# A change to a kernel

A Trainium2 kernel in Tile. Each change is traced through the code before it is run; then its result is given, and at the end why.

## The inputs

From the reference program:

~~~python
D_MODEL = 1024
BATCH = 1
SEQ = 512
DEPTH = 2
CHUNK = 64
D_RWKV = D_MODEL // 2
HEAD_SIZE = 64
N_HEADS = D_RWKV // HEAD_SIZE
D_DECAY_LORA = max(32, int(round(1.8 * D_MODEL ** 0.5 / 32)) * 32)
D_AAA_LORA = max(32, int(round(1.8 * D_MODEL ** 0.5 / 32)) * 32)
D_MV_LORA = max(32, int(round(0.7 * D_MODEL ** 0.5 / 32)) * 32)
D_GATE_LORA = max(32, int(round(0.6 * D_MODEL ** 0.8 / 32)) * 32)
D_POOL = D_MODEL // 2
POOL_WINDOWS = (2, 4, 8, 16)
N_POOL_GROUPS = len(POOL_WINDOWS)
POOL_GROUP = D_POOL // N_POOL_GROUPS
D_FF = ((8 * D_MODEL // 3 + 255) // 256) * 256
N_SHIFT = 3 * D_RWKV + D_DECAY_LORA + D_AAA_LORA + D_GATE_LORA
N_IN = N_SHIFT + D_POOL + 2 * D_MODEL
N_MOD = 6 * D_MODEL
EPS_RMS = 1e-6
EPS_GN = 64e-5
kernel_name = "hybrid_rwkv7_multipool_adaln_trunk"
_drawn_inputs = setup_inputs
def setup_inputs(seed: int = 0) -> dict:
    key = jax.random.key(seed)
    ks = iter(jax.random.split(key, 32))
    f32 = jnp.float32
    def nrm(shape, s):
        return jax.random.normal(next(ks), shape, f32) * s
    def uni(shape, lo, hi):
        return jax.random.uniform(next(ks), shape, f32, lo, hi)
    L, Lv = DEPTH, DEPTH - 1
    return {
        "x": nrm((BATCH, SEQ, D_MODEL), 1.0),
        "c": nrm((BATCH, D_MODEL), 1.0),
        "ada_w": nrm((L, D_MODEL, N_MOD), 0.5 * D_MODEL ** -0.5),
        "ada_b": nrm((L, N_MOD), 0.1),
        "norm1_g": 1.0 + nrm((L, D_MODEL), 0.1),
        "w_in": nrm((L, D_MODEL, N_IN), D_MODEL ** -0.5),
        "v_down": nrm((Lv, D_MODEL, D_MV_LORA), D_MODEL ** -0.5),
        "mu_shift": uni((L, N_SHIFT), 0.0, 1.0),
        "mu_v": uni((Lv, D_MV_LORA), 0.0, 1.0),
        "w0": uni((L, D_RWKV), -6.0, -1.0),
        "w_up": nrm((L, D_DECAY_LORA, D_RWKV), 0.5 * D_DECAY_LORA ** -0.5),
        "a0": nrm((L, D_RWKV), 0.1),
        "a_up": nrm((L, D_AAA_LORA, D_RWKV), 0.5 * D_AAA_LORA ** -0.5),
        "v0": nrm((Lv, D_RWKV), 0.1),
        "v_up": nrm((Lv, D_MV_LORA, D_RWKV), 0.5 * D_MV_LORA ** -0.5),
        "g_up": nrm((L, D_GATE_LORA, D_RWKV), D_GATE_LORA ** -0.5),
        "k_k": 0.85 + nrm((L, D_RWKV), 0.05),
        "k_a": 1.0 + nrm((L, D_RWKV), 0.05),
        "r_k": nrm((L, N_HEADS, HEAD_SIZE), 0.1),
        "lnx_g": 1.0 + nrm((L, D_RWKV), 0.1),
        "lnx_b": nrm((L, D_RWKV), 0.02),
        "pool_w": nrm((L, N_POOL_GROUPS, POOL_GROUP, POOL_GROUP), POOL_GROUP ** -0.5),
        "pool_scale": 1.0 + nrm((L, D_POOL), 0.1),
        "proj_a": nrm((L, D_RWKV, D_MODEL), D_RWKV ** -0.5),
        "proj_b": nrm((L, D_POOL, D_MODEL), D_POOL ** -0.5),
        "w_out": nrm((L, D_MODEL, D_MODEL), D_MODEL ** -0.5),
        "norm2_g": 1.0 + nrm((L, D_MODEL), 0.1),
        "w_gu": nrm((L, D_MODEL, 2 * D_FF), D_MODEL ** -0.5),
        "w_down": nrm((L, D_FF, D_MODEL), D_FF ** -0.5),
        "final_g": 1.0 + nrm((D_MODEL,), 0.1),
    }
def setup_inputs(seed=0):
    import zlib
    import numpy as np
    out = dict(_drawn_inputs(seed))
    spreads = {}
    factors = {'v_down': 2.925,
     'mu_v': 6.544,
     'w_up': 8.0,
     'a0': 8.0,
     'v0': 8.0,
     'v_up': 2.981,
     'k_k': 5.308,
     'k_a': 5.143,
     'lnx_g': 4.264,
     'lnx_b': 8.0}
    for name, (base, spread) in spreads.items():
        noise = np.random.default_rng([zlib.crc32(name.encode()), seed]).standard_normal(out[name].shape)
        drawn = base * np.exp(spread * noise) if base else spread * noise
        out[name] = __import__('jax').numpy.asarray(drawn.astype(out[name].dtype))
    for name, factor in factors.items():
        out[name] = (out[name] * factor).astype(out[name].dtype)
    return out
~~~

## The kernel

This version passes the check below. Parts that the changes do not touch are left out, as marked.

~~~python
import itertools
import math
from contextlib import ExitStack
import numpy as np
import concourse.bacc as bacc
import concourse.bass as bass
import concourse.tile as tile
from concourse import mybir
from concourse.bass_utils import run_bass_kernel_spmd
F32 = mybir.dt.float32
F32R = mybir.dt.float32r
AF = mybir.ActivationFunctionType
ALU = mybir.AluOpType
PSUM = bass.MemoryType.PSUM
DRAM = bass.MemoryType.DRAM
P = 128
D = 1024
S = 512
L = 2
KC = D // P
FF = 2816
FC = FF // P
NJ = 4
C = 64
NC_ = S // C
N_SHIFT = 1824
N_POOL = 512
WINDOWS = (2, 4, 8, 16)
PAD = 16
DECAY = math.exp(-0.5)
EPS_RMS = 1e-6
EPS_GN = 64e-5
O_R, O_K, O_V, O_WL, O_GL = 0, 512, 1024, 1536, 1664
LORA, GL, GV, POOL0, KRV0, GATE0 = 0, 1, 2, 3, 7, 19
N_CH = 35
COLS = {}
def _layout():
    at = 0
    for l in range(L):
        for name, n in (
            ("ada_b", 48), ("norm1_g", 8), ("mu", 15), ("w0", 4), ("a0", 4), ("v0", 4),
            ("k_k", 4), ("k_a", 4), ("r_k", 4), ("lnx_g", 4), ("lnx_b", 4),
            ("pool_scale", 4), ("norm2_g", 8),
        ):
            COLS[name, l] = at
            at += n
    COLS["final_g"] = at
    return at + 8
N_COLS = _layout()
PARS = [(0, slice(0, C), slice(C, P)), (1, slice(C, P), slice(0, C))]
SOME = (1, 1)
NORM = (16, 4)
EARLY = (5, 6, 4, 4)
HEAD = (2, 3, 0)
SLOT = (
    (5, 0, 1), (1, 0, 1), (1, 0, 0), (3, 0, 0), (3, 0, 0),
    (2, 0, 0), (3, 0, 1), (0, 1, 0), (0, 1, 0), (6, 1, 0),
)
SOLVE = (51, 2)
CHAIN = (1, 2, 1, 1)
ALL = slice(0, S)
HALVES = (slice(0, S // 2), slice(S // 2, S))
CST = {"ident": (0, 128), "block": (128, 128), "mask": (256, 128), "reset": (384, 512), "count": (896, 64)}
N_CST = 960
def constants():
    cst = np.zeros((P, N_CST), np.float32)
    p = np.arange(P)
    cst[:, 0:128] = np.eye(P)
    cst[:, 128:256] = (p[:, None] // C) == (p[None, :] // C)
    s, t = (p % C)[:, None], np.arange(C)[None, :]
    cst[:, 256:320] = s < t
    cst[:, 320:384] = s <= t
    cst[:, 384:896] = (np.arange(S) % C != 0)[None, :]
    for g, w in enumerate(WINDOWS):
        cst[:, 896 + 16 * g : 912 + 16 * g] = (1.0 / np.minimum(np.arange(1, 17), w))[None, :]
    return cst
class Trunk:
    def __init__(self, ctx, tc, a, out):
        self.ctx, self.tc, self.nc, self.a, self.out = ctx, tc, tc.nc, a, out
        self.pinned, self.last = False, None
        nc = self.nc
        pool = lambda **k: ctx.enter_context(self.pool(**k))
        self.const = pool(name="const", bufs=1)
        self.wraw = pool(name="wraw", bufs=4)
        self.whl = pool(name="whl", bufs=2)
        self.hp = pool(name="hp", bufs=1)
        self.psum = pool(name="psum", bufs=4, space=PSUM)
        self.dram = pool(name="dram", bufs=1, space=DRAM)
        self.cst = self.const.tile([P, N_CST], F32, name="cst")
        self.cols = self.const.tile([P, N_COLS], F32, name="cols")
        self.ones = self.const.tile([P, P], F32, name="ones")
        self.blockr = self.const.tile([P, P], F32R, name="blockr")
        self.mean = self.const.tile([P, 1], F32, name="mean")
        self.eps = self.const.tile([P, 2], F32, name="eps")
        self.mods = [self.const.tile([P, 48], F32, name=f"mods{l}") for l in range(L)]
        self.gsc = [self.const.tile([P, 16], F32, name=f"gsc{l}") for l in range(L)]
        self.omm = [self.const.tile([P, 15], F32, name=f"omm{l}") for l in range(L)]
        self.omka = [self.const.tile([P, 4], F32, name=f"omka{l}") for l in range(L)]
        self.xs = [self.dram.tile([P, S], F32, name=f"xs{k}") for k in range(KC)]
        self.vf = [self.dram.tile([P, S], F32, name=f"vf{j}") for j in range(NJ)]
    def pool(self, **k):
        if "space" in k:
            return self.tc.tile_pool(**k)
        return self.tc.tile_pool(reuse_waits="tile", **k)
    def c(self, name):
        at, n = CST[name]
        return self.cst[:, at : at + n]
    def col(self, key, i, rows=slice(0, P)):
        at = COLS[key] + i
        return self.cols[rows, at : at + 1]
    def acc(self):
        return self.psum.tile([P, S], F32, tag="acc", name="acc")
    def m(self):
        return self.psum.tile([P, S], F32, tag="m", name="m")
    def weights(self, src, engine=None, pool=None):
        nc = self.nc
        raw = self.wraw.tile([P, 1024], F32, tag="raw", name="raw")
        nc.sync.dma_start(raw, src)
        hi = (pool or self.whl).tile([P, 1024], F32R, tag="whi", name="whi")
        lo = (pool or self.whl).tile([P, 1024], F32R, tag="wlo", name="wlo")
        nc.scalar.copy(hi, raw)
        (engine or nc.vector).tensor_tensor(lo, raw, hi.bitcast(F32), ALU.subtract)
        return hi, lo
    def weights_in(self, l, i, engine=None, pool=None):
        if i != GV:
            return self.weights(self.a["w_in"][l, i], engine, pool)
        nc = self.nc
        raw = self.wraw.tile([P, 1024], F32, tag="raw", name="raw")
        nc.sync.dma_start(raw, self.a["w_in"][l, i])
        both = (pool or self.whl).tile([P, 1024], F32R, tag="whi", name="whi")
        cut = lambda t, at: t.rearrange("p (k n) -> p k n", n=P)[:, :, at : at + C]
        nc.scalar.copy(cut(both, 0), cut(raw, 0))
        (engine or nc.vector).tensor_tensor(cut(both, C), cut(raw, C), cut(both, 0).bitcast(F32), ALU.subtract)
        return both, None
    def mm(self, *args, transpose=False, **k):
        tensor = self.nc.tensor
        i = (tensor.transpose if transpose else tensor.matmul)(*args, **k).ins
        if self.pinned and self.last:
            order = mybir.DependencyInfo(mybir.DependencyClass.NoSync, mybir.DependencyReason.DATA)
            self.tc.add_manual_dep(i, self.last.name, order, reason="order")
        self.last = i
    def block(self, ps, w, i, hi, lo, start, stop):
        if w[1] is None:
            passes = [(ps, P, hi), (ps[0:C], C, lo)]
            for n, (o, m, x) in enumerate(passes if start else passes[::-1]):
                self.mm(o, w[0][:, i * P : i * P + m], x, start=start and n == 0, stop=stop and n == 1)
            return
        wh, wl = w[0][:, i * P : (i + 1) * P], w[1][:, i * P : (i + 1) * P]
        self.mm(ps, wh, hi, start=start, stop=False)
        self.mm(ps, wh, lo, start=False, stop=False)
        self.mm(ps, wl, hi, start=False, stop=stop)
    def split(self, hi, lo, x, engine=None):
        nc = self.nc
        nc.scalar.copy(hi, x)
        (engine or nc.vector).tensor_tensor(lo, x, hi.bitcast(F32), ALU.subtract)
    def rows(self, l, i, pool=None):
        raw = (pool or self.wraw).tile([P, 1024], F32, tag="raw", name="raw")
        self.nc.sync.dma_start(raw, self.a["ada"][l, i])
        return raw
    def modulation(self, l, which, raws=None):
        nc = self.nc
        b = COLS["ada_b", l]
        for i in which:
            raw = raws[i] if raws else self.rows(l, i)
            nc.vector.tensor_tensor_reduce(
                out=raw, in0=raw, in1=self.cact, scale=1.0, scalar=self.cols[:, b + i : b + i + 1],
                op0=ALU.mult, op1=ALU.add, accum_out=self.mods[l][:, i : i + 1],
            )
    def some(self, n):
        for _ in range(n):
            if self.todo:
                l, i = self.todo.pop(0)
                self.modulation(l, [i])
    def gains(self, l, which, lo=0, hi=KC):
        nc = self.nc
        g = COLS[("norm1_g", "norm2_g")[which], l]
        at = 24 * which + 8
        nc.vector.scalar_tensor_tensor(
            out=self.gsc[l][:, 8 * which + lo : 8 * which + hi], in0=self.mods[l][:, at + lo : at + hi],
            scalar=1.0, in1=self.cols[:, g + lo : g + hi], op0=ALU.add, op1=ALU.mult,
        )
    def start(self):
        nc, a = self.nc, self.a
        self.cact = self.const.tile([P, D], F32, name="cact")
        nc.sync.dma_start(self.cact, a["c"].partition_broadcast(P))
        nc.sync.dma_start(self.cols, a["cols"])
        nc.sync.dma_start(self.cst, a["cst"])
        nc.gpsimd.memset(self.ones, 1.0)
        nc.scalar.copy(self.blockr, self.c("block"))
        nc.gpsimd.memset(self.mean, 1.0 / D)
        nc.gpsimd.memset(self.eps[:, 0:1], EPS_RMS)
        nc.gpsimd.memset(self.eps[:, 1:2], EPS_GN)
        nc.scalar.activation(self.cact, self.cact, AF.Silu)
        self.sqrt_soon()
        for l in range(L):
            k = COLS["k_a", l]
            m = COLS["mu", l]
            nc.gpsimd.tensor_scalar(
                self.omm[l], self.cols[:, m : m + 15], -1.0, 1.0, ALU.mult, ALU.add
            )
            nc.gpsimd.tensor_scalar(
                self.omka[l], self.cols[:, k : k + 4], -1.0, 1.0, ALU.mult, ALU.add
            )
    def sqrt_soon(self):
        t = self.const.tile([P, 2], F32, tag="soon", name="soon")
        self.tc.keep_in_program_order(self.nc.scalar.activation(t, self.eps, AF.Sqrt))
    def square(self, x, k, hs):
        nc = self.nc
        if k == 0:
            self.ssum = self.tmp.tile([P, S], F32, tag="ssum", name="ssum", bufs=1)
            nc.scalar.activation(self.ssum[:, hs], x[:, hs], AF.Square)
        else:
            sq = self.tmp.tile([P, S], F32, tag="sq", name="sq", bufs=2)
            nc.scalar.activation(sq[:, hs], x[:, hs], AF.Square)
            nc.vector.tensor_tensor(self.ssum[:, hs], self.ssum[:, hs], sq[:, hs], ALU.add)
    def rstd(self, hs, between=lambda: None):
        nc = self.nc
        n = (hs.stop - hs.start) // P
        st = self.m()
        for w in range(n):
            at = hs.start + w * P
            self.mm(st[:, w : w + 1], self.ssum[:, at : at + P], self.mean, start=True, stop=True)
        r = self.tmp.tile([P, 4], F32, tag="r4", name="r4", bufs=2)
        nc.scalar.activation(r[:, 0:n], st[:, 0:n], AF.Sqrt, bias=self.eps[:, 0:1])
        nc.vector.reciprocal(r[:, 0:n], r[:, 0:n])
        dg = self.tmp.tile([P, S], F32, tag="sq", name="dg", bufs=2)
# ... lines 227 to 231 left out
        rb = st[:, 0 : n * P]
        self.mm(rb, self.ones, dg[:, 0 : n * P], start=True, stop=True)
        return rb
    def new_h(self):
        self.h = [
            (
                self.hp.tile([P, S], F32R, tag=f"hh{k}", name="hh"),
                self.hp.tile([P, S], F32R, tag=f"hl{k}", name="hl"),
            )
            for k in range(KC)
        ]
    def modulated(self, l, which, x, rb, k, hs):
        nc = self.nc
        n = hs.stop - hs.start
        t = self.tmp.tile([P, S], F32, tag="nt", name="nt", bufs=2)[:, 0:n]
        nc.vector.tensor_tensor(t, x[:, hs], rb, ALU.mult)
        h = self.tmp.tile([P, S], F32, tag="nh", name="nh", bufs=2)[:, 0:n]
        sh = self.mods[l][:, 24 * which + k : 24 * which + k + 1]
        g = self.gsc[l][:, 8 * which + k : 8 * which + k + 1]
        self.behind = nc.vector.tensor_scalar(h, t, g, sh, ALU.mult, ALU.add)
        hi, lo = self.h[k]
        nc.scalar.copy(hi[:, hs], h)
        (nc.gpsimd if k % 2 else nc.vector).tensor_tensor(lo[:, hs], h, hi[:, hs].bitcast(F32), ALU.subtract)
    def residual(self, m, ps, l, which, x, hs):
        nc = self.nc
        at = 16 + 24 * which + m
        nc.vector.scalar_tensor_tensor(
            out=x[:, hs], in0=ps[:, hs], scalar=self.mods[l][:, at : at + 1], in1=x[:, hs],
            op0=ALU.mult, op1=ALU.add,
        )
        self.square(x, m, hs)
    def stream(self, items, bank=None):
        ws = [self.weights(*items[0][0])] if items else []
        for i, (_, done) in enumerate(items):
            if i + 1 < len(items):
                ws.append(self.weights(*items[i + 1][0]))
            ps = (bank or self.acc)()
            for k in range(KC):
                self.block(ps, ws[i], k, *self.h[k], k == 0, k == KC - 1)
                if k == KC - 1:
                    done(ps)
                yield
    def go(self, stream, n=None):
        while n is None or n > 0:
            if next(stream, self) is self:
                return
            n = n and n - 1
    def outer(self, banks, ws, hs):
        for k in range(KC):
            hi, lo = self.h[k]
            for ps, w in zip(banks, ws):
                self.block(ps[:, hs], w, k, hi[:, hs], lo[:, hs], k == 0, k == KC - 1)
                yield
    def banked(self, ws):
        return [self.acc() if i < 4 else self.m() for i in range(len(ws))]
    def onward(self, l, which, xs, soon, late, last):
        self.new_h()
        a, b = HALVES
        self.go(last(a))
        ws, banks = soon(), None
        self.pinned = True
        under = last(b)
        for hs in HALVES:
            self.go(under, NORM[0])
# ... lines 296 to 298 left out
            self.go(under)
            if banks is None:
                ws += late()
                banks = self.banked(ws)
            under = self.outer(banks, ws, hs)
        self.go(under)
        self.pinned = False
        return banks
    def shifted(self, l, ps, mu, dst):
        nc = self.nc
        if mu == GV:
            z = self.pt("z")[0:C]
            dst = dst[0:C]
            nc.scalar.copy(z, ps[C:])
            nc.vector.tensor_tensor(z, z, ps[0:C], ALU.add)
            n, x = C, z
        else:
            n, x = P, ps
        nc.scalar.activation(dst, x, AF.Copy, scale=self.omm[l][0:n, mu : mu + 1])
        nc.vector.scalar_tensor_tensor(
            out=dst[:, 1:], in0=x[:, 0 : S - 1], scalar=self.col(("mu", l), mu, slice(0, n)), in1=dst[:, 1:],
            op0=ALU.mult, op1=ALU.add,
        )
    def loras(self, l, sm, sl):
        nc = self.nc
        sub = lambda out, x, hi: nc.vector.tensor_tensor(out, x, hi.bitcast(F32), ALU.subtract)
        raw = [self.wraw.tile([P, 1024], F32, tag="raw", name="raw") for _ in range(3)]
        nc.sync.dma_start(raw[0], self.a["wa_up"][l])
        nc.sync.dma_start(raw[1][0:96, :], self.a["gv_up"][l])
        nc.sync.dma_start(raw[2][:, 0:512], self.a["g_up"][l])
        self.wa = [sl.tile([P, n], F32R, name=f"wa{n}") for n in (1024, 512)]
        nc.scalar.copy(self.wa[0], raw[0])
        for par, h, o in PARS:
            cs = slice(par * 512, (par + 1) * 512)
            sub(self.wa[1][h], raw[0][h, cs], self.wa[0][h, cs])
        self.wgv = [p.tile([96, 512], F32R, name="wgv") for p in (sm, sl)[: l + 1]]
        for i in range(l + 1):
            cs = slice(512 * i, 512 * i + 512)
            nc.scalar.copy(self.wgv[i], raw[1][0:96, cs])
            sub(self.wgv[i][64:96], raw[1][64:96, cs], self.wgv[i][64:96])
        self.wg = [sm.tile([P, 512], F32R, name=f"wg{i}") for i in range(2)]
        self.split(*self.wg, raw[2][:, 0:512])
        self.xwa = [sl.tile([P, S], F32R, name=f"xwa{i}") for i in range(2)]
        self.xgv = [p.tile([96, S], F32R, name="xgv") for p in (sm, sl)[: l + 1]]
        self.xg = [sm.tile([P, S], F32R, name=f"xg{i}") for i in range(2)]
# ... lines 344 to 361 left out
    def gate(self, j, pool):
        nc = self.nc
        js = slice(j * P, (j + 1) * P)
        ps = self.m()
        self.mm(ps, self.wgv[0][:, js], self.xgv[0], start=True, stop=False)
        for w, x in ((0, 0), (0, 1), (1, 0)):
            self.mm(ps, self.wg[w][:, js], self.xg[x], start=False, stop=(w == 1))
        g = pool.tile([P, S], F32, tag="o", name="g", bufs=2)
        nc.scalar.copy(g, ps)
        nc.sync.dma_start(self.g[:, j, :], g)
    def up(self, i, js):
        nc = self.nc
        ps = self.m()
        h = PARS[i][1]
        self.mm(
            ps, self.wa[0][:, 512 * i + js.start : 512 * i + js.stop], self.xwa[i], start=True, stop=False
        )
        self.mm(ps, self.wa[1][h, js], self.xwa[i][h], start=False, stop=True)
        return ps
    def pt(self, name):
        return self.pre.tile([P, S], F32, tag="p", name=name)
    def pooled(self, l, zs, st, fill):
        nc, tc = self.nc, self.tc
        with self.pool(name="pl", bufs=1, side="right") as pl:
            pw = pl.tile([P, 512], F32, name="pw")
            nc.sync.dma_start(pw, self.a["pool_w"][l])
            yb = []
            for g in range(4):
                ps = zs[g]
                self.some(SOME[0])
                z = pl.tile([P, PAD + S], F32, tag="z", name="z", bufs=2)
                nc.gpsimd.memset(z[:, 0:PAD], 0.0)
                nc.scalar.copy(z[:, PAD:], ps)
                s, n = z, 1
                for i in range(g + 1):
                    q = pl.tile([P, PAD + S], F32, tag="q", name="q", bufs=2)
                    o = 2 * n - 1
                    eng = nc.gpsimd if i % 2 == 0 else nc.vector
                    eng.tensor_tensor(q[:, o:], s[:, o:], s[:, o - n : PAD + S - n], ALU.add)
                    s, n = q, 2 * n
                pd = pl.tile([P, S], F32, tag="pd", name="pd", bufs=2)
                nc.vector.scalar_tensor_tensor(
                    out=pd, in0=s[:, PAD:], scalar=1.0 / n, in1=z[:, PAD:], op0=ALU.mult, op1=ALU.subtract
                )
                hd = pl.tile([P, 16], F32, tag="hd", name="hd", bufs=2)
                nc.vector.tensor_tensor(
                    hd, s[:, PAD : PAD + 16], self.c("count")[:, 16 * g : 16 * g + 16], ALU.mult
                )
                nc.vector.tensor_tensor(pd[:, 0:16], hd, z[:, PAD : PAD + 16], ALU.subtract)
                self.go(st, KC)
                self.go(fill, EARLY[g])
                self.gate(g, pl)
                py = self.m()
                self.mm(py, pw[:, g * P : (g + 1) * P], pd, start=True, stop=True)
                sc = self.col(("pool_scale", l), g)
                hi = pl.tile([P, S], F32R, tag=f"yh{g}", name="yh")
                lo = pl.tile([P, S], F32R, tag=f"yl{g}", name="yl")
                nc.scalar.activation(hi, py, AF.Copy, scale=sc)
                nc.vector.scalar_tensor_tensor(
                    out=lo, in0=py, scalar=sc, in1=hi.bitcast(F32), op0=ALU.mult, op1=ALU.subtract
                )
                yb.append((hi, lo))
            self.pb = []
            for m in range(KC):
                if m % 2 == 0:
                    w = self.weights(self.a["proj_b"][l, m // 2])
                ps = self.acc()
                for k in range(4):
                    self.block(ps, w, 4 * (m % 2) + k, *yb[k], k == 0, k == 3)
                o = pl.tile([P, S], F32, tag="o", name="o", bufs=2)
                nc.scalar.copy(o, ps)
                d = self.dram.tile([P, S], F32, tag=f"pb{m}", name="pb")
                nc.sync.dma_start(d, o)
                self.pb.append(d)
                self.some(SOME[1])
    def sums(self, x):
        hi = self.pre.tile([P, S], F32R, tag="p", name="hi")
        self.nc.scalar.copy(hi, x)
        lo = self.pre.tile([P, S], F32R, tag="p", name="lo")
        self.nc.vector.tensor_tensor(lo, x, hi.bitcast(F32), ALU.subtract)
        ps = self.m()
        self.mm(ps, self.blockr, hi, start=True, stop=False)
        self.mm(ps, self.blockr, lo, start=False, stop=True)
        return ps
    def prepare(self, l, j):
        nc, pre = self.nc, self.pre
# ... lines 448 to 459 left out
        nc.scalar.activation(n, k, AF.Square, scale=self.col(("k_k", l), j))
# ... lines 461 to 476 left out
        pp = pre.tile([P, NC_, C + 1], F32, tag="p", name="pp")
# ... lines 478 to 480 left out
        nc.scalar.activation(pi, lc, AF.Exp, scale=DECAY)
# ... lines 482 to 490 left out
        bk = pre.tile([P, NC_, 2, C], F32, tag="bk", name="bk", bufs=2)
# ... lines 492 to 547 left out
    def solve(self):
        nc, tc = self.nc, self.tc
        B = 32
        units = [(j, c) for j in range(NJ) for c in range(NC_)]
        with self.pool(name="sv", bufs=1, side="right") as sv:
            tmp = sv.tile([P, B, B], F32, name="tmp")
            A = sv.tile([P, B, B], F32, name="A")
            T = sv.tile([P, B, B], F32, name="T")
            tn = sv.tile([P, B, B], F32, name="tn")
# ... lines 557 to 569 left out
            for s in range(B - 1):
# ... lines 571 to 577 left out
                nc.vector.tensor_tensor(
                    T[:, s + 1 :, 0 : s + 1], T[:, s + 1 :, 0 : s + 1], tmp[:, 0:n, 0 : s + 1], ALU.subtract
                )
            yield
# ... lines 582 to 590 left out
            for g in range(2):
                ps = self.m()
                for i in range(16):
                    j, c = units[16 * g + i]
                    for par, (r0, r1) in enumerate(below):
                        self.mm(
                            ps[r1, i * B : (i + 1) * B], self.ar[r0, j, par, c, B : 2 * B],
                            tn[r0, 16 * g + i, :], start=True, stop=True, tile_position=(r0.start, r1.start),
                        )
                for r0, r1 in below:
                    nc.scalar.copy(y1[r1, us(g), :], ps[r1].rearrange("p (u t) -> p u t", t=B))
                yield
            for g in range(2):
                ps = self.m()
                for i in range(16):
                    x = 16 * g + i
                    for r0, r1 in below:
                        self.mm(
                            ps[r0, i * B : (i + 1) * B], y1[r1, x, :], self.tt[r1, x, B : 2 * B],
                            start=True, stop=True, tile_position=(r1.start, r0.start),
                        )
                for r0, r1 in below:
# ... lines 613 to 620 left out
    def chain(self, l, sc):
# ... lines 622 to 627 left out
        for c in range(NC_):
            z = self.m()
            for j, par, h, o in units:
                rows = slice(0, P) if c else o
                self.mm(
                    z[h, js(j)], self.ar[rows, j, par, c, 0:C], self.vt[rows, j, c, par, :],
                    start=True, stop=True, tile_position=(rows.start, h.start),
                )
            zs = sc.tile([P, NJ * C], F32, tag="zs", name="zs", bufs=1)
# ... lines 637 to 640 left out
            for j, par, h, o in units:
                self.mm(u[h, js(j)], self.tt[h, j * NC_ + c, :], zs[h, js(j)], start=True, stop=True)
            for par, h, o in PARS:
                copy = nc.scalar.copy if par else nc.vector.tensor_copy
                copy(self.vt[h, :, c, par, :], heads(u)[h])
            next(read, None)
            yield 1
            hn = None
            if c < NC_ - 1:
                hp = self.m()
                for j, par, h, o in units:
                    self.mm(
                        hp[h, js(j)], self.bt[:, j, par, c, :], self.vt[:, j, c, par, :], start=True, stop=True
                    )
                hn = sc.tile([P, NJ, C], F32, tag="hn", name="hn", bufs=2)
                pc = self.pc[:, :, c : c + 1]
                if c:
                    nc.vector.tensor_tensor(hn, heads(hp), hk, ALU.add)
                else:
                    nc.vector.tensor_copy(hn, heads(hp))
                for par, h, o in PARS:
                    nc.vector.tensor_tensor(
                        self.vt[h, :, c + 1, par, :], hn[h], pc[h].to_broadcast([C, NJ, C]), ALU.mult
                    )
                nc.gpsimd.tensor_tensor(hn, hn, pc.to_broadcast([P, NJ, C]), ALU.mult)
            if c % 2 == 0:
                y2 = self.acc().rearrange("p (c n) -> p c n", c=2)
            y = y2[:, c % 2, :]
            if c:
                for j, par, h, o in units:
                    self.mm(y[h, js(j)], self.kr[h, j, c, C:P], hk[h, j, :], start=(j == 0), stop=False)
            for j, par, h, o in units:
                self.mm(
                    y[h, js(j)], self.ar[:, j, par, c, C:P], self.vt[:, j, c, par, :],
                    start=(not c and j == 0), stop=(j == NJ - 1),
                )
            next(read, None)
# ... lines 678 to 685 left out
    def read(self, l, sc, c, y):
        nc = self.nc
        ts = slice(c * C, (c + 2) * C)
        b = sc.tile([P, NJ, 2 * C], F32, tag="b", name="b", bufs=2)
        nc.sync.dma_start(b, self.bv[:, :, ts])
        g = sc.tile([P, NJ, 2 * C], F32, tag="g", name="g", bufs=2)
        nc.sync.dma_start(g, self.g[:, :, ts])
        n = 2 * NJ
        st = sc.tile([P, n, 6], F32, tag="st", name="st", bufs=2)
        mv = sc.tile([P, n, 2], F32, tag="mv", name="mv", bufs=2)
# ... lines 696 to 703 left out
        yn = sc.tile([P, n, C], F32, tag="yn", name="yn", bufs=1)
        yield
        yt = self.acc().rearrange("p (j t) -> p j t", t=2 * C)
        for k in range(2):
            for i in range(NJ * k, NJ * k + NJ):
                nc.vector.tensor_scalar(
                    yn[:, i, :], y8[:, i, :], mv[:, i, 0:1], mv[:, i, 1:2], ALU.subtract, ALU.mult
                )
            yield
        for k in range(2):
            for i in range(2):
                at = NJ * k + 2 * i
                self.mm(
                    yt[:, 2 * i : 2 * i + 2, k * C : (k + 1) * C],
                    yn[:, at : at + 2, :].rearrange("p j t -> p (j t)"), self.c("ident"), transpose=True,
                )
        for j in range(NJ):
            nc.vector.scalar_tensor_tensor(
                out=b[:, j, :], in0=yt[:, j, :], scalar=self.col(("lnx_g", l), j), in1=b[:, j, :],
                op0=ALU.mult, op1=ALU.add,
            )
        nc.gpsimd.tensor_tensor(b, b, g, ALU.mult)
        hi, lo = self.ya[0][:, :, ts], self.ya[1][:, :, ts]
        nc.scalar.copy(hi, b)
        nc.vector.tensor_tensor(lo, b, hi.bitcast(F32), ALU.subtract)
    def mixer(self, l):
        nc, tc = self.nc, self.tc
        right = ExitStack()
        low = ExitStack()
        self.pre = right.enter_context(self.pool(name="pre", bufs=13, side="right"))
        sl = right.enter_context(self.pool(name="sl", bufs=1, side="right"))
        sm = low.enter_context(self.pool(name="sm", bufs=1, side="right"))
        zs = [self.early.pop(g) for g in range(POOL0, KRV0) if g in self.early]
        rest = range(POOL0 + len(zs), KRV0)
        st = self.stream([((self.a["w_in"][l, g],), zs.append) for g in rest], self.m)
        self.go(st, KC)
        self.loras(l, sm, sl)
        self.g = self.dram.tile([P, NJ, S], F32, tag="g", name="gd")
        self.krv = {}
        def krv(j, i):
            def done(ps):
                if i == 0:
                    self.krv[j] = []
                t = self.pt("krv"[i])
                self.shifted(l, ps, 3 + 3 * j + i, t)
                self.krv[j].append(t)
            return (self.a["w_in"][l, KRV0 + 3 * j + i],), done
        fill = self.stream([krv(j, i) for j in range(NJ) for i in range(3)])
        prep = [self.prepare(l, j) for j in range(NJ)]
        self.pooled(l, zs, st, fill)
        st = fill
        low.close()
        gate = {}
        with ExitStack() as ctx:
            ga = ctx.enter_context(self.pool(name="ga", bufs=2))
            def gated(i, m):
                def done(ps):
                    g = ga.tile([P, S], F32, tag="g", name="g")
                    nc.scalar.activation(g, ps, AF.Sigmoid)
                    d = self.dram.tile([P, S], F32, tag=f"g{i}{m}", name="gd")
                    nc.sync.dma_start(d, g)
                    gate[i, m] = d
                return (self.a["w_in"][l, GATE0 + 8 * i + m], nc.gpsimd), done
            gates = self.stream([gated(i, m) for i in range(2) for m in range(KC)])
            rw = ctx.enter_context(self.pool(name="rw", bufs=1))
            self.kr = rw.tile([P, NJ, NC_, P], F32, name="kr")
            self.ar = rw.tile([P, NJ, 2, NC_, P], F32, name="ar")
            self.bt = rw.tile([P, NJ, 2, NC_, C], F32, name="bt")
            self.vt = rw.tile([P, NJ, NC_, 2, C], F32, name="vt")
            self.pc = rw.tile([P, NJ, NC_], F32, name="pc")
            self.bv = self.dram.tile([P, NJ, S], F32, tag="bv", name="bvd")
            for n in HEAD:
                self.go(st, n)
                next(prep[0])
            self.go(st, 3 * KC - sum(HEAD) - sum(EARLY))
            for j in range(NJ):
                last = j == NJ - 1
                for n, ahead, some in SLOT:
                    self.go(gates if last else st, (n + 1) // 2 if last else n)
                    if some:
                        self.some(1)
                    if not ahead:
                        next(prep[j], None)
                    elif not last:
                        next(prep[j + 1])
            right.close()
            gp = ctx.enter_context(self.pool(name="gp", bufs=1))
            self.tt = gp.tile([P, NJ * NC_, C], F32, name="tt")
            solve = self.solve()
            next(solve)
            self.go(gates, SOLVE[0])
            self.pinned = True
            for _ in solve:
                self.go(gates, SOLVE[1])
            yap = right.enter_context(self.pool(name="ya", bufs=1, side="right"))
            self.ya = [yap.tile([P, NJ, S], F32R, name=n) for n in ("yah", "yal")]
            with self.pool(name="ch", bufs=1) as sc:
                for step in self.chain(l, sc):
                    self.go(gates, CHAIN[step])
            self.pinned = False
            self.go(gates)
        ya = [(self.ya[0][:, j, :], self.ya[1][:, j, :]) for j in range(NJ)]
        self.xp = self.left.enter_context(self.pool(name="xp", bufs=1))
        self.tmp = self.left.enter_context(self.pool(name="t2", bufs=1))
        self.some(len(self.todo) - 8)
        if l == 0:
            self.gains(l, 1)
        with ExitStack() as ctx:
            mx = ctx.enter_context(self.pool(name="mx", bufs=1))
            mixed = []
            with self.pool(name="mg", bufs=3) as mg:
                for m in range(KC):
                    if m % 2 == 0:
                        w = self.weights(self.a["proj_a"][l, m // 2])
                    ps = self.acc()
                    for k in range(4):
                        self.block(ps, w, 4 * (m % 2) + k, *ya[k], k == 0, k == 3)
                    g0, g1, pb = (mg.tile([P, S], F32, tag=n, name=n) for n in ("g0", "g1", "pb"))
                    nc.sync.dma_start(g0, gate[0, m])
                    nc.sync.dma_start(g1, gate[1, m])
                    nc.sync.dma_start(pb, self.pb[m])
                    nc.gpsimd.tensor_tensor(g1, g1, pb, ALU.mult)
                    nc.vector.tensor_tensor(g0, ps, g0, ALU.mult)
                    nc.vector.tensor_tensor(g0, g0, g1, ALU.add)
                    hi = mx.tile([P, S], F32R, name=f"mh{m}")
                    lo = mx.tile([P, S], F32R, name=f"ml{m}")
                    self.split(hi, lo, g0)
                    mixed.append((hi, lo))
            right.close()
            self.sqrt_soon()
            wo = ctx.enter_context(self.pool(name="wo", bufs=3))
            wk = ctx.enter_context(self.pool(name="wk", bufs=4))
            def product(m, w, hs):
                ps = self.acc() if hs.start == 0 else self.m()
                for k in range(KC):
                    hi, lo = mixed[k]
                    self.block(ps[:, hs], w, k, hi[:, hs], lo[:, hs], k == 0, k == KC - 1)
                    if k == KC - 1:
                        self.residual(m, ps, l, 0, self.x[m], hs)
                    yield
            for m in range(KC):
                x = self.xp.tile([P, S], F32, tag=f"x{m}", name="x")
                nc.sync.dma_start(x, self.a["x"][m] if l == 0 else self.xs[m])
                self.x.append(x)
            wout = lambda m, pool=None: self.weights(self.a["w_out"][l, m], None, pool)
            for m in range(5):
                self.go(product(m, wout(m), ALL))
            w = [wout(m, wo) for m in range(5, KC)]
            self.banks = self.onward(
                l, 1, self.x,
                lambda: [self.weights(self.a["w_gu"][l, i], nc.gpsimd if i % 2 else None, wk) for i in range(4)],
                lambda: [],
                lambda hs: itertools.chain(*(product(5 + i, w[i], hs) for i in range(3))),
            )
    def mlp(self, l):
        nc, tc = self.nc, self.tc
        right, left = ExitStack(), ExitStack()
        mr = right.enter_context(self.pool(name="mr", bufs=1, side="right"))
        ml = left.enter_context(self.pool(name="ml", bufs=1))
        hid = []
        for m in range(FC):
            ps = []
            for i in range(2 * m, 2 * m + 2):
                if i < len(self.banks):
                    ps.append(self.banks[i])
                else:
                    w = self.weights(self.a["w_gu"][l, i], nc.gpsimd if i % 2 == 1 else None)
                    ps.append(self.acc())
                    for k in range(KC):
                        self.block(ps[-1], w, k, *self.h[k], k == 0, k == KC - 1)
                    with tc.issue_after(self.behind.ins):
                        self.some(1)
            s = mr.tile([P, S], F32, tag="s", name="s", bufs=2)
            nc.scalar.activation(s, ps[0], AF.Silu)
            nc.vector.tensor_tensor(s, s, ps[1], ALU.mult)
            pool = ml if m < 8 else mr
            hi = pool.tile([P, S], F32R, name=f"fh{m}")
            lo = pool.tile([P, S], F32R, name=f"fl{m}")
            self.split(hi, lo, s)
            hid.append((hi, lo))
        self.sqrt_soon()
        if l < L - 1:
            self.gains(l + 1, 0)
        t3 = right.enter_context(self.pool(name="t3", bufs=1, side="right"))
        ws = {}
        def product(m, hs):
            ps = self.acc() if hs.start == 0 else self.m()
            for k in range(FC):
                n = m * FC + k
                if n // 8 not in ws:
                    ws[n // 8] = self.weights(
                        self.a["w_down"][l, n // 8], None, t3 if n // 8 == FC - 1 else None
                    )
                hi, lo = hid[k]
                self.block(ps[:, hs], ws[n // 8], n % 8, hi[:, hs], lo[:, hs], k == 0, k == FC - 1)
                if k == FC - 1:
                    self.residual(m, ps, l, 1, self.x[m], hs)
                    if l < L - 1:
                        nc.sync.dma_start(self.xs[m][:, hs], self.x[m][:, hs])
                yield
# ... lines 904 to 906 left out
        if l < L - 1:
            self.gains(l + 1, 1)
            def weights(i, pool=None):
                return self.weights_in(l + 1, i, nc.gpsimd if i % 2 else None, pool)
            def late():
                right.close()
                left.close()
                wk = self.left.enter_context(self.pool(name="wk", bufs=2))
                return [weights(i, wk) for i in range(2, 4)]
            banks = self.onward(l + 1, 0, self.x, lambda: [weights(i) for i in range(2)], late, lambda hs: product(KC - 1, hs))
            self.early = dict(enumerate(banks))
        else:
            self.go(product(KC - 1, HALVES[0]))
            under = product(KC - 1, HALVES[1])
            self.pinned = True
            for hs in HALVES:
                self.go(under, NORM[0])
# ... lines 924 to 931 left out
                self.go(under)
            right.close()
            left.close()
    def run(self):
        nc, tc = self.nc, self.tc
        with self.pool(name="t1", bufs=1) as self.tmp, self.pool(name="w0", bufs=7) as w0:
            xin = []
            for k in range(KC):
                x = w0.tile([P, S], F32, name=f"xi{k}", bufs=1)
                nc.sync.dma_start(x, self.a["x"][k])
                xin.append(x)
            self.start()
            for k in range(KC):
                self.square(xin[k], k, ALL)
            ws, raws = [], {}
            for k in range(KC):
                raws[KC + k] = self.rows(0, KC + k, w0)
                raws[k] = self.rows(0, k, w0)
                if k < KRV0:
                    ws.append(self.weights_in(0, k, nc.gpsimd, w0))
            self.new_h()
            rb = self.rstd(ALL)
            for k in range(KC):
                self.modulation(0, (KC + k, k), raws)
                self.gains(0, 0, k, k + 1)
                self.modulated(0, 0, xin[k], rb, k, ALL)
            banks = self.banked(ws)
            self.go(self.outer(banks, ws, ALL))
            self.early = dict(enumerate(banks))
        self.todo = [(0, i) for i in range(16, 48)]
        for l in range(L):
            self.x = []
            with ExitStack() as self.left:
                self.mixer(l)
                if l < L - 1:
                    self.todo += [(l + 1, i) for i in range(48)]
                self.mlp(l)
def lay_out(i):
    f = np.float32
    con = np.ascontiguousarray
    i = {k: np.asarray(v) for k, v in i.items()}
    a = {"c": con(i["c"][0]), "cst": constants()}
    a["x"] = con(i["x"][0].T.reshape(KC, P, S))
    a["ada"] = con(i["ada_w"].transpose(0, 2, 1).reshape(L, 48, P, D))
    def blocks(w, kc):
        l, k, n = w.shape
        w = w.reshape(l, kc, P, n // P, P).transpose(0, 3, 2, 1, 4)
        return w
# ... lines 980 to 985 left out
    for g in range(4):
        idx.append((POOL0 + g, np.arange(N_SHIFT + g * P, N_SHIFT + (g + 1) * P)))
    for j in range(NJ):
        for n, o in enumerate((O_K, O_R, O_V)):
            idx.append((KRV0 + 3 * j + n, np.arange(o + j * P, o + (j + 1) * P)))
    for g in range(16):
        at = N_SHIFT + N_POOL + g * P
        idx.append((GATE0 + g, np.arange(at, at + P)))
    for ch, cols in idx:
        win[:, :, ch * P : ch * P + len(cols)] = i["w_in"][:, :, cols]
# ... lines 996 to 1021 left out
    def put(key, v):
        v = v.reshape(-1, P).T
        cols[:, COLS[key] : COLS[key] + v.shape[1]] = v
# ... lines 1025 to 1033 left out
def build(nc, arrays):
    aps = {
        n: nc.dram_tensor(f"in_{n}", v.shape, F32, kind="ExternalInput").ap() for n, v in arrays.items()
    }
    out = nc.dram_tensor("out_y", (KC, P, S), F32, kind="ExternalOutput").ap()
    with tile.TileContext(nc) as tc, ExitStack() as ctx:
        Trunk(ctx, tc, aps, out).run()
def kernel(**inputs):
    nc = bacc.Bacc("TRN2", target_bir_lowering=False, num_devices=1)
    arrays = lay_out(inputs)
    build(nc, arrays)
    r = run_bass_kernel_spmd(nc, [{f"in_{n}": v for n, v in arrays.items()}], core_ids=[0])
    y = r.results[0]["out_y"]
    return np.ascontiguousarray(y.reshape(D, S).T).reshape(1, S, D)
~~~

## The check

Each version is built for the chip and then run in the instruction-level simulator with its race detector on. The run must end, and the outputs must be finite and agree with the reference within bounds. A version can fail by a data race, a semaphore race, a deadlock, NaN or inf, wrong values, a read of memory that it has not written, or a refusal by the build. The simulator fills memory that was never written with NaN and refuses most reads of bytes that still belong to an earlier tile. Tile gives a tile its slot at its first write; tiles of one tag take their slots in the order in which the code first writes them, while other ready work may be reordered; a deadlock over slots is found when the kernel is built. The race detector takes semaphore waits and drains, with what follows from them, as order. Queue order serves between TensorE's matmuls and transposes, except in the row-tile case below; on another engine it does not order a compute instruction's write after an earlier compute instruction's read, whatever the distance. It also counts as data races, when nothing orders them, two engines on one PSUM bank and 32-partition quadrant, reads included; two matmuls from different row tiles of one tiling mode into one bank and quadrant; and two Pool instructions in which different Q7 cores both read or both write the same 16 partitions, the cores being counted from each operand's start partition. A wait on an engine's compute instruction covers its earlier compute instructions. Most reads of SBUF or PSUM bytes last written under another tensor's name are refused, padding included.

## Change 1, to the kernel above

~~~diff
--- before.py
+++ after.py
@@ -77,11 +77,12 @@
 class Trunk:
     def __init__(self, ctx, tc, a, out):
         self.ctx, self.tc, self.nc, self.a, self.out = ctx, tc, tc.nc, a, out
-        self.pinned, self.last = False, None
+        self.pinned, self.last, self.by_dma = False, None, False
+        self.third, self.turn, self.ahead = None, 0, 1
         nc = self.nc
         pool = lambda **k: ctx.enter_context(self.pool(**k))
         self.const = pool(name="const", bufs=1)
-        self.wraw = pool(name="wraw", bufs=4)
+        self.wraw = pool(name="wraw", bufs=3)
         self.whl = pool(name="whl", bufs=2)
         self.hp = pool(name="hp", bufs=1)
         self.psum = pool(name="psum", bufs=4, space=PSUM)
@@ -116,10 +117,19 @@
         nc = self.nc
         raw = self.wraw.tile([P, 1024], F32, tag="raw", name="raw")
         nc.sync.dma_start(raw, src)
-        hi = (pool or self.whl).tile([P, 1024], F32R, tag="whi", name="whi")
-        lo = (pool or self.whl).tile([P, 1024], F32R, tag="wlo", name="wlo")
+        if pool is None:
+            pool = self.whl
+            if self.third is not None:
+                self.turn = (self.turn + 1) % 3
+                pool = self.whl if self.turn else self.third
+        hi = pool.tile([P, 1024], F32R, tag="whi", name="whi")
+        lo = pool.tile([P, 1024], F32R, tag="wlo", name="wlo")
         nc.scalar.copy(hi, raw)
-        (engine or nc.vector).tensor_tensor(lo, raw, hi.bitcast(F32), ALU.subtract)
+        if self.by_dma:
+            nc.scalar.activation(lo, raw, AF.Copy, scale=-1.0)
+            nc.gpsimd.dma_start(lo, src, accum_op=ALU.add)
+        else:
+            nc.vector.tensor_tensor(lo, raw, hi.bitcast(F32), ALU.subtract)
         return hi, lo
     def weights_in(self, l, i, engine=None, pool=None):
         if i != GV:
@@ -261,10 +271,10 @@
         )
         self.square(x, m, hs)
     def stream(self, items, bank=None):
-        ws = [self.weights(*items[0][0])] if items else []
+        ws = []
         for i, (_, done) in enumerate(items):
-            if i + 1 < len(items):
-                ws.append(self.weights(*items[i + 1][0]))
+            while len(ws) < min(len(items), i + 1 + self.ahead):
+                ws.append(self.weights(*items[len(ws)][0]))
             ps = (bank or self.acc)()
             for k in range(KC):
                 self.block(ps, ws[i], k, *self.h[k], k == 0, k == KC - 1)
@@ -730,7 +740,9 @@
         nc, tc = self.nc, self.tc
         right = ExitStack()
         low = ExitStack()
-        self.pre = right.enter_context(self.pool(name="pre", bufs=13, side="right"))
+        deep = ExitStack()
+        self.third = deep.enter_context(self.pool(name="third", bufs=1, side="right"))
+        self.pre = right.enter_context(self.pool(name="pre", bufs=11, side="right"))
         sl = right.enter_context(self.pool(name="sl", bufs=1, side="right"))
         sm = low.enter_context(self.pool(name="sm", bufs=1, side="right"))
         zs = [self.early.pop(g) for g in range(POOL0, KRV0) if g in self.early]
@@ -752,6 +764,7 @@
         prep = [self.prepare(l, j) for j in range(NJ)]
         self.pooled(l, zs, st, fill)
         st = fill
+        self.ahead, self.by_dma = 2, True
         low.close()
         gate = {}
         with ExitStack() as ctx:
@@ -830,7 +843,9 @@
                     self.split(hi, lo, g0)
                     mixed.append((hi, lo))
             right.close()
+            deep.close()
             self.sqrt_soon()
+            self.by_dma, self.third, self.ahead = False, None, 1
             wo = ctx.enter_context(self.pool(name="wo", bufs=3))
             wk = ctx.enter_context(self.pool(name="wk", bufs=4))
             def product(m, w, hs):
~~~

### Trace

1. Hunks, in order.
 - `__init__`: adds `by_dma=False`, `third=None`, `turn=0`, `ahead=1`; `wraw` goes from 4 slots to 3.
 - `weights`: a three-way choice between `whl` (2 slots) and `third` (1 slot) for tags `whi`/`wlo`. Under `by_dma`, `lo` is made by an ACT copy with scale -1 and an accumulating Pool DMA from `src`; otherwise always by VectorE.
 - `stream`: `ws` is filled up to `i + 1 + self.ahead`.
 - `mixer`, start: pool `third` on the right; `pre` goes from 13 slots to 11.
 - `mixer`, after `pooled`: `ahead, by_dma = 2, True`.
 - `mixer`, after the second `right.close()`: `deep.close()`, and the flags are reset.

2. Space, with `third`, `pre`, `sl` and `rw` open at once. One weight slot is 1024·4 = 4096 B, so `wraw` gives back 4096 B. `third` takes `whi` + `wlo` = 8192 B. The largest printed tile of tag `p` is `pp`, 8·65·4 = 2080 B (65·32, so no padding); two fewer slots give back 4160 B. Net: 8192 - 4096 - 4160 = -64 B. `prepare` is partly left out, but a larger hidden `p` tile would only give back more. The tightest stage therefore shrinks by 64 B.

3. After the first `right.close()`, `third` stays open without `pre`'s saving, so the net is +4096 B. There `pre` (11·2080 = 22880 B plus `bk`, 2·4096 B) and `sl` (about 14 KiB) are gone, some 45 KiB. `gp` (8 KiB) with `sv` (four 4 KiB tiles) comes in, later `ya` (16 KiB) with `ch` (about 14 KiB): about 38 KiB. In the merge the 80 KiB of `rw` is gone, against `xp` 16, `t2` about 14, `mx` 32 and `mg` 18 KiB. There is room.

4. Pool nesting on the right: `third`, `pre`, `sl`, `sm`, `pl`. `low.close()` and `right.close()` peel `sm`, then `sl` and `pre`. `sv` opens and closes, `ya` opens, `right.close()` ends it, and `deep.close()` ends `third`. Last in, first out holds. Between `deep.close()` and `self.third = None` stands only `sqrt_soon()`, which takes no weight.

5. Does any code need more than 3 `raw` slots at once? `loras` declares exactly three and issues three DMAs before the printed copies: 3 of 3. In `onward` for layer 1, `weights(0)` and `weights(1)` may hold two raws while `whl` still serves `product(KC - 1, ...)`, since that product uses w_down blocks 19 and 20 from `whl`. Blocks 2 and 3 then want two more: one gets the third slot, the other waits. The products' matmuls need no further raw, so they finish and free `whl`, then the raws. No circle.

6. Slots of the rotation, layer 0. `early` holds four pool banks, so `st` is empty. `turn` runs 1, 2, 0: K0 and K1 to `whl`, K2 to `third`, K3 to `whl` after K0. `EARLY` sums to 19, so `fill` stops after 3 of 8 blocks of K2. Then `proj_b`: B0 to `whl` (K1's slot), B1 to `third`, still held by K2.

7. Does B1 wait for ever? K2's other five blocks come later in the code, in `HEAD` (2, 3, 0). They accumulate into an `acc` tile already first written, their operands are present, and `pinned` is False, so they may be scheduled ahead of B1's blocked copy. They need no new `acc` tile. K2 ends and B1 gets the slot. B2 can take B0's slot once B0's matmuls end, and B3 likewise follows B2, although K3 keeps the other `whl` slot until after the eight `proj_b` banks. This circle does not form.

8. Layer 1: 12 krv + 4 proj_b + 16 gates + 4 proj_a = 36 weights ran in layer 0, so `turn` is 0 again. Pool blocks 4, 5, 6 take `whl`, `whl`, `third`. K0 is written after block 4 ended, K1 after `go(st, KC)` ended block 5, and K2 at fill step 9, after block 6 ended. The rest repeats steps 6 and 7.

9. With `ahead = 2`: item 3 loads K4 (`third`, after B1) and K5 (`whl`); item 4 loads K6 into `whl` as K3 has ended; item 5 loads K7 into `third` as K4 has ended. From item 4 on, item i+2 always takes the place of item i-1. The last load is K11, at item 9. `SLOT` sums to 24, times three is 72, plus 24 gives 96 steps, so `st` ends before `gates` starts. G0, G1, G2 take `whl`, `third`, `whl`; K9, K10 and K11 are finished or about to be, with their matmuls earlier in the code. The same distance of three holds for the gates under `pinned`, where only TensorE order is fixed and every reader of the old slot stands earlier.

10. Is the accumulating DMA legal? The Trainium skill gives both accumulate and cast to the GpSimd queue and says an fp32r destination always casts; the line is `nc.gpsimd.dma_start(lo, src, accum_op=ALU.add)`, from DRAM to SBUF. No PSUM and no transpose. It does not say whether the two combine in one DMA, so a small risk of refusal remains. Each row is one contiguous 4 KiB run, and each destination element is named once.

11. Order around it. The same skill warns that nothing holds the destination bytes between the accumulate's read and its write. `lo` is first written by ACT, and the DMA writes the same tile, so the write-after-write dependency gives a wait. The matmuls read `lo` after the DMA. The next user of the slot waits for the tile's accessors, the DMA among them. `src` is a kernel input that nobody writes. `raw` is read only by the two ACT operations, and its release covers both.

12. Value: ACT writes `lo` as fp32r of `-raw`, the negative of `hi` under sign-symmetric rounding; adding `raw` gives `raw - hi`, as the subtract did. A rounding difference at a tie would leave `hi + lo` off by one fp32r step in that element. `raw` is not negated in place, so `hi` is unaffected. No element is read unwritten: both ACT operations cover `[P, 1024]`.

13. The ignored `engine` argument moves subtracts to VectorE; both inputs start at partition 0 and lie in SBUF. Items `(src, nc.gpsimd)` still unpack into `weights`. `weights_in` for `GV` keeps its own path.

14. `pre` with 11 slots: the krv tiles of j+1 (3) can live beside those of j (3), plus `sums`' `hi` and `lo` (2) and temporaries. That is 8 named, leaving 3 for `pp` and others. Which tiles stay alive across `prepare`'s yields is left out, so a slot circle there can be neither shown nor excluded.

15. Weighing: no printed line yields a fault. The riskiest new access is the accumulate into `lo`, closed by the tracked ACT write before it and by the matmul's dependency on the same tile. Remaining doubts are a slot deadlock in `prepare` with 11 slots, then a refusal of an accumulate with an fp32r destination. The forecast is that the version should pass.

Verdict before the run: it passes the check (chance of passing: 70 in 100).

### Result

The version passed the check. It also gave the right result on a Trainium2 chip.

## Why change 1 passed

A near version deadlocked:

~~~text
DeadlockException: Deadlock detected!
Tile whi_838 (needed by I-840, InstTensorCopy from kernel.py::127) is waiting for a slot of tag 'whi' (without tag= or offset=, a tile's tag is its name) of pool 'whl' (bufs=2); all of that tag's slots are held by whi_661, whi_760.
Tile wlo_839 (needed by I-841, InstActivation from kernel.py::129) is waiting for a slot of tag 'wlo' (without tag= or offset=, a tile's tag is its name) of pool 'whl' (bufs=2); all of that tag's slots are held by wlo_662, wlo_761.
[cut]
~~~

From that version to this one (the hunks that bear on the fault; 2 others are left out):

~~~diff
--- before.py
+++ after.py
@@ -79,9 +79,9 @@
         self.ctx, self.tc, self.nc, self.a, self.out = ctx, tc, tc.nc, a, out
         self.pinned, self.last, self.by_dma = False, None, False
-        self.third, self.turn = None, 0
+        self.third, self.turn, self.ahead = None, 0, 1
         nc = self.nc
         pool = lambda **k: ctx.enter_context(self.pool(**k))
         self.const = pool(name="const", bufs=1)
-        self.wraw = pool(name="wraw", bufs=2)
+        self.wraw = pool(name="wraw", bufs=3)
         self.whl = pool(name="whl", bufs=2)
         self.hp = pool(name="hp", bufs=1)
@@ -272,8 +272,8 @@
         self.square(x, m, hs)
     def stream(self, items, bank=None):
-        ws = [self.weights(*x[0]) for x in items[:2]]
+        ws = []
         for i, (_, done) in enumerate(items):
-            if i + 2 < len(items):
-                ws.append(self.weights(*items[i + 2][0]))
+            while len(ws) < min(len(items), i + 1 + self.ahead):
+                ws.append(self.weights(*items[len(ws)][0]))
             ps = (bank or self.acc)()
             for k in range(KC):
@@ -766,4 +765,5 @@
         self.pooled(l, zs, st, fill)
         st = fill
+        self.ahead, self.by_dma = 2, True
         low.close()
         gate = {}
@@ -846,5 +846,5 @@
             deep.close()
             self.sqrt_soon()
-            self.by_dma, self.third = False, None
+            self.by_dma, self.third, self.ahead = False, None, 1
             wo = ctx.enter_context(self.pool(name="wo", bufs=3))
             wk = ctx.enter_context(self.pool(name="wk", bufs=4))
~~~

The place most easily broken is the meeting of `fill` and `proj_b`, which share `whl` and `third`. Tiles of one tag are first written in code order, so a krv block that has not begun cannot take an `acc` bank before the `proj_b` banks ahead of it.

In the near version `stream` loaded two items ahead from the start. `EARLY` gives 19 steps, so K0 and K1 end, K2 stops after 3 of 8 blocks, and K3 and K4 are already loaded, both in `whl`. The rotation sends B0 to `third` and B1 to `whl`. B1 needs K3's or K4's slot; their matmuls need `acc` banks that come after B1's.

The message fits: `whi_838` waits on `whl`, held by `whi_661` and `whi_760`, with the `wlo` tiles alike. It does not name the weights; B1, K3 and K4 are likely.

Here `ahead` starts at 1, and `self.ahead, self.by_dma = 2, True` stands after `self.pooled(l, zs, st, fill)`. At `proj_b` only K2 and K3 are held. K2, whose bank is already begun, can finish and free `third` for B1, while B0 and B2 pass through the other `whl` slot. The rule comes from Tile's slot order and the message. The near program was never built, so it reached no chip.

The trace in hindsight. Steps 6 and 7 decided it: the rotation worked out by hand, and K2's remaining five blocks able to run early because their bank was already written. Recounted: 19 early steps, 24 per `SLOT`, 96 in all, 36 weights in layer 0, -64 B.

Step 7 did not say that depth 1 before `proj_b` is what keeps the circle open. Step 14 rested on the left-out `prepare`; the completed build settles that 11 slots of `pre` suffice. Step 10's doubt about an accumulate into an fp32r destination is settled by the build and by the right result on the chip. Step 12's sign-symmetric rounding was assumed; the agreeing outputs support it, without testing ties.

To carry over: when prefetch in a paused stream is deepened, list which weight slots it holds when other code takes the same pool, and check that each pool so taken keeps at least one slot that is free or whose holder can finish without a bank whose first write comes after the waiting weight's.
